# A change to a kernel

A Trainium2 kernel in Tile. Each change is traced through the code before it is run; then its result is given, and at the end why.

## The inputs

From the reference program:

~~~python
D_MODEL = 1024
BATCH = 1
SEQ = 512
DEPTH = 1
N_GROUPS_A = 8
GROUP_DIM_A = 64
WIDTH_A = N_GROUPS_A * GROUP_DIM_A
CHUNK = 128
N_HEADS_B = 8
HEAD_DIM_B = 64
WIDTH_B = N_HEADS_B * HEAD_DIM_B
MOBA_BLOCK = 256
MOBA_TOPK = 3
Q_BLOCK = 64
ROPE_THETA = 10000.0
D_FF = 2816
CONV_WIDTH = 3
DEEPNORM_ALPHA = (2.0 * DEPTH) ** 0.25
DEEPNORM_BETA = (8.0 * DEPTH) ** -0.25
LN_EPS = 1e-5
PROJ_WIDTH = 2 * WIDTH_A + 3 * WIDTH_B + 2 * D_MODEL
kernel_name = "hybrid_sgu_moba_convffn_deepnorm"
_first_inputs = setup_inputs
_narrow_inputs = setup_inputs
~~~

The reference program's inputs, by name, type and shape:

~~~text
x: float32 [1, 512, 1024]
w_in: float32 [1, 1024, 4608]
b_gate: float32 [1, 2048]
sgu_ln_g: float32 [1, 512]
sgu_ln_b: float32 [1, 512]
w_spatial: float32 [1, 8, 128, 128]
b_spatial: float32 [1, 8, 128]
w_branch_a: float32 [1, 512, 1024]
w_branch_b: float32 [1, 512, 1024]
w_out: float32 [1, 1024, 1024]
ln1_g: float32 [1, 1024]
ln1_b: float32 [1, 1024]
w_up: float32 [1, 1024, 5632]
conv_w: float32 [1, 3, 5632]
conv_b: float32 [1, 5632]
w_down: float32 [1, 2816, 1024]
ln2_g: float32 [1, 1024]
ln2_b: float32 [1, 1024]
~~~

## The kernel

This version passes the check below. Lines that stand in the diff are not repeated here, as marked.

~~~python
# ... lines 1 to 4 stand in the diff
from concourse import mybir
from concourse._compat import with_exitstack
from concourse.masks import make_identity
F32 = mybir.dt.float32
F32R = mybir.dt.float32r
AF = mybir.ActivationFunctionType
ALU = mybir.AluOpType
AX = mybir.AxisListType
P = 128
S = 512
TT = S // P
D = 1024
KT = D // P
W = 512
NG = 8
NH = 8
HD = 64
HP = NH // 2
FF = 2816
NP = FF // P
ALPHA = float(2.0 ** 0.25)
EPS = 1e-5
THETA = 10000.0
# ... lines 28 to 33 stand in the diff
C_OUT = C_BRANCH + 8
C_UP = C_OUT + 8
C_DOWN = C_UP + 2 * NP
N_CHUNKS = C_DOWN + 22
@with_exitstack
def decoder_layer(ctx: ExitStack, tc: tile.TileContext, wts, xT, x, rope, wsp, par, sgu_gb, ln_gb, out):
    nc = tc.nc
    ctx.enter_context(tc.manual_schedule())
    const = ctx.enter_context(tc.tile_pool(name="const", bufs=1))
    big = ctx.enter_context(tc.tile_pool(name="big", bufs=17))
    ring = ctx.enter_context(tc.tile_pool(name="ring", bufs=SPLIT_BUFS))
    raws = ctx.enter_context(tc.tile_pool(name="raws", bufs=RAW_BUFS))
# ... lines 46 to 72 stand in the diff
            i = state["split"]
            issue(i + 1)
            if i in resident:
                t = unit([P, 2, CH], F32R, f"res{i}")
                h, l = t[:, 0], t[:, 1]
            else:
                h = ring.tile([P, CH], F32R, tag="wh", name=f"wh{i}")
                l = ring.tile([P, CH], F32R, tag="wl", name=f"wl{i}")
            split(h, l, raw.pop(i))
            whl[i] = (h, l)
            state["split"] += 1
            issue(i + 1 + RAW_BUFS)
    def chunk(i, ahead=3):
        split_to(i + ahead)
        return whl.pop(i)
    def mm3(ps, wh, wl, ah, al, w_moving, start, stop):
        if w_moving:
            nc.tensor.matmul(ps, ah, wh, start=start, stop=False)
            nc.tensor.matmul(ps, ah, wl, start=False, stop=False)
            nc.tensor.matmul(ps, al, wh, start=False, stop=stop)
        else:
            nc.tensor.matmul(ps, wh, ah, start=start, stop=False)
            nc.tensor.matmul(ps, wh, al, start=False, stop=False)
            nc.tensor.matmul(ps, wl, ah, start=False, stop=stop)
    def hl_tiles(name, n):
        ts = [unit([P, 2, 2, 512], F32R, f"{name}{i}") for i in range(n)]
# ... lines 99 to 155 stand in the diff
        r = t2.tile([P, NH, HD], F32, tag="t2", name=f"{name}r{t}")
        m = t2.tile([P, NH, HD], F32, tag="t2", name=f"{name}m{t}")
        nc.vector.tensor_mul(m[:, :, 0:32], pv[:, :, 32:64], sinT[:, None, 0:32].to_broadcast([P, NH, 32]))
        nc.vector.tensor_mul(m[:, :, 32:64], pv[:, :, 0:32], sinT[:, None, 32:64].to_broadcast([P, NH, 32]))
# ... lines 160 to 284 stand in the diff
    mt, mh, ml = hl_tiles("m", KT // 2)
    for f in range(KT):
        h, l = chunk(C_BRANCH + f)
# ... lines 288 to 294 stand in the diff
            c = slice((4 + k) * P, (5 + k) * P)
            mm3(pb, h[:, c], l[:, c], ybh(k), ybl(k), False, k == 0, k == 3)
        nc.vector.tensor_mul(ga, pa, ga)
        nc.vector.tensor_mul(gb, pb, gb)
        nc.vector.tensor_add(ga, ga, gb)
        split(mh(f), ml(f), ga)
        if f == 2:
# ... lines 302 to 427 stand in the diff
def _tok_chunks(w):
    r = _rows(w, 512)
    nb, _, kt, _ = r.shape
    return r.reshape(nb, P, kt // 2, 2, 512).transpose(0, 2, 1, 3, 4).reshape(-1, P, CH)
def _feat_chunks(w):
    return _rows(w, P).reshape(-1, P, w.shape[0])
def _rope_tables():
    half = HD // 2
    inv = np.float32(THETA) ** (-np.arange(half, dtype=np.float32) / np.float32(half))
    ang = np.arange(S, dtype=np.float32)[:, None] * inv[None, :].astype(np.float32)
    cos, sin = np.cos(ang), np.sin(ang)
    cc = np.concatenate([cos, cos], 1)
    ss = np.concatenate([-sin, sin], 1)
    sc = np.float32(HD ** -0.5)
    t = np.stack([cc * sc, ss * sc, cc, ss]).astype(np.float32)
    return np.ascontiguousarray(t.reshape(4, TT, P, HD).transpose(2, 0, 1, 3))
def kernel(**inputs):
    import concourse.bacc as bacc
    from concourse.bass_utils import run_bass_kernel_spmd
    a = {k: np.asarray(v) for k, v in inputs.items()}
    w_in = a["w_in"][0]
    cuts = np.cumsum([0, W, W, W, W, W, D, D])
    uA, vA, qB, kB, vB, gA, gB = (w_in[:, cuts[i]:cuts[i + 1]] for i in range(7))
    up = a["w_up"][0]
    up = _feat_chunks(up).reshape(2, NP, P, CH).transpose(1, 0, 2, 3).reshape(-1, P, CH)
    br = np.concatenate([_feat_chunks(a["w_branch_a"][0]), _feat_chunks(a["w_branch_b"][0])], axis=2)
    wts = np.concatenate([_tok_chunks(kB), _tok_chunks(qB), _tok_chunks(vA), _tok_chunks(uA), _tok_chunks(vB),
                          _feat_chunks(gA), _feat_chunks(gB), br, _tok_chunks(a["w_out"][0]), up,
                          _tok_chunks(a["w_down"][0])])
    x = a["x"][0]
    col = lambda v: v.reshape(-1, P).T
    par = np.concatenate([col(a["b_gate"][0]), a["b_spatial"][0].T,
                          *(col(a["conv_w"][0, k]) for k in range(3)), col(a["conv_b"][0]),
                          np.zeros((P, 8), np.float32)], axis=1)
    feeds = {
        "wts": wts,
        "xT": x.T.reshape(KT, P, S).transpose(1, 0, 2),
        "x": x.reshape(TT, P, D).transpose(1, 0, 2),
        "rope": _rope_tables(),
        "wsp": a["w_spatial"][0].transpose(2, 0, 1),
        "par": par,
        "sgu_gb": np.concatenate([a["sgu_ln_g"][0], a["sgu_ln_b"][0]]),
        "ln_gb": np.stack([np.concatenate([a["ln1_g"][0], a["ln1_b"][0]]),
                           np.concatenate([a["ln2_g"][0], a["ln2_b"][0]])]),
    }
    feeds = {k: np.ascontiguousarray(v) for k, v in feeds.items()}
    nc = bacc.Bacc("TRN2", target_bir_lowering=False, num_devices=1)
    aps = [nc.dram_tensor(k, v.shape, mybir.dt.from_np(v.dtype), kind="ExternalInput").ap() for k, v in feeds.items()]
    o = nc.dram_tensor("y", (S, D), F32, kind="ExternalOutput").ap()
    with tile.TileContext(nc) as tc:
        decoder_layer(tc, *aps, o)
    r = run_bass_kernel_spmd(nc, [feeds], core_ids=[0])
    return r.results[0]["y"].reshape(1, S, D)
~~~

## The check

Each version is built for the chip and then run in the instruction-level simulator with its race detector on. The run must end, and the outputs must be finite and agree with the reference within bounds. A version can fail by a data race, a semaphore race, a deadlock, NaN or inf, wrong values, a read of memory that it has not written, or a refusal by the build. The simulator fills memory that was never written with NaN and refuses most reads of bytes that still belong to an earlier tile. Tile gives a tile its slot at its first write; tiles of one tag take their slots in the order in which the code first writes them, while other ready work may be reordered; a deadlock over slots is found when the kernel is built.

## Change 1, to the kernel above

~~~diff
--- before.py
+++ after.py
@@ -1,4 +1,6 @@
+from collections import deque
 from contextlib import ExitStack
+from functools import partial
 import numpy as np
 import concourse.bass as bass
 import concourse.tile as tile
@@ -28,6 +30,7 @@
 CH = 1024
 RAW_BUFS = 3
 SPLIT_BUFS = 3
+WAKE = 16
 N_TOK = 5
 C_GATE = 4 * N_TOK
 C_BRANCH = C_GATE + 16
@@ -46,27 +49,52 @@
     t4 = ctx.enter_context(tc.tile_pool(name="t4", bufs=4))
     t2 = ctx.enter_context(tc.tile_pool(name="t2", bufs=3))
     small = ctx.enter_context(tc.tile_pool(name="small", bufs=4))
-    pacc = ctx.enter_context(tc.tile_pool(name="pacc", bufs=4, space=bass.MemoryType.PSUM))
-    pw2 = ctx.enter_context(tc.tile_pool(name="pw2", bufs=2, space=bass.MemoryType.PSUM))
+    psum = ctx.enter_context(tc.tile_pool(name="psum", bufs=1, space=bass.MemoryType.PSUM))
     def unit(shape, dt, name):
         return big.tile(shape, dt, tag="u", name=name)
-    def acc(name):
-        return pacc.tile([P, 512], F32, tag="acc", name=name)
-    def w2(name):
-        return pw2.tile([P, 2, 512], F32, tag="w2", name=name)
+    def bank(i, name):
+        return psum.tile([P, 512], F32, tag=f"bank{i}", name=name)
     def f32(ap):
         return ap.bitcast(F32)
     def split(hi, lo, src):
         nc.scalar.activation(hi, src, AF.Copy)
         nc.vector.tensor_sub(lo, src, f32(hi))
+    fill = deque()
+    def tick(n=1):
+        for _ in range(min(n, len(fill))):
+            fill.popleft()()
+    def flush():
+        tick(len(fill))
+    prm = const.tile([P, 208], F32, name="prm")
+    bg = prm[:, 0:16]
+    bs = prm[:, 16:24]
+    cw = prm[:, 24:24 + 132].rearrange("p (k f) -> p k f", k=3)
+    cb = prm[:, 156:200]
+    lnp = const.tile([P, 2, D], F32, name="lnp")
+    tabs = unit([P, 2, 4, 4, 64], F32, "tabs")
+    sgb = tabs[:, 1].rearrange("p a b c -> p (a b c)")
+    wt = unit([P, 2, NG, P], F32, "wt")
     raw, whl = {}, {}
     state = {"dma": 0, "split": 0}
-    resident = set(range(C_OUT + 4, C_OUT + 8)) | set(range(N_CHUNKS - 4, N_CHUNKS))
+    resident = set(range(C_OUT + 4, C_OUT + 8)) | {C_UP + 3} | set(range(N_CHUNKS - 4, N_CHUNKS))
+    with_chunk = {
+        5: lambda: nc.sync.dma_start(tabs[:, 0], rope),
+        8: lambda: nc.sync.dma_start(sgb, sgu_gb.partition_broadcast(P)),
+        9: lambda: nc.sync.dma_start(wt[:, 0], wsp),
+        10: lambda: nc.sync.dma_start(prm, par),
+    }
     def issue(n):
         while state["dma"] < min(n, N_CHUNKS):
             i = state["dma"]
             raw[i] = raws.tile([P, CH], F32, tag="raw", name=f"raw{i}")
-            nc.sync.dma_start(raw[i], wts[i])
+            if i == 0:
+                for kk in range(2):
+                    c = slice(kk * 512, (kk + 1) * 512)
+                    nc.sync.dma_start(raw[i][:, c], wts[i][:, c])
+            else:
+                nc.sync.dma_start(raw[i], wts[i])
+            if i in with_chunk:
+                with_chunk[i]()
             state["dma"] += 1
     def split_to(n):
         while state["split"] < min(n, N_CHUNKS):
@@ -99,57 +127,70 @@
         hi = lambda k: ts[k // 2][:, k % 2, 0]
         lo = lambda k: ts[k // 2][:, k % 2, 1]
         return ts, hi, lo
-    xs, xh, xl = hl_tiles("xT", KT // 2)
-    xraw = []
-    for i in range(KT // 2):
-        r = t4.tile([P, 2, 512], F32, tag="t4", name=f"xr{i}")
-        nc.scalar.dma_start(r, xT[:, 2 * i:2 * i + 2])
-        xraw.append(r)
-    issue(RAW_BUFS)
     ident = const.tile([P, P], F32, name="ident")
     make_identity(nc, ident)
+    wake = bank(7, "wake")
+    for i in range(WAKE):
+        nc.tensor.matmul(wake[:, 0:P], ident, ident, start=True, stop=True)
+    xs, xh, xl = hl_tiles("xT", KT // 2)
+    xraw = [t4.tile([P, 2, 512], F32, tag="t4", name=f"xr{i}") for i in range(KT // 2)]
+    nc.scalar.dma_start(xraw[0][:, 0], xT[:, 0])
+    issue(1)
+    nc.scalar.dma_start(xraw[0][:, 1], xT[:, 1])
+    for i in range(1, KT // 2):
+        nc.sync.dma_start(xraw[i], xT[:, 2 * i:2 * i + 2])
+        issue(min(i + 1, RAW_BUFS))
+    issue(RAW_BUFS)
     mask = const.tile([P, P], F32, name="mask")
     nc.gpsimd.memset(mask, 0.0)
     nc.gpsimd.affine_select(mask, mask, pattern=[[-1, P]], compare_op=ALU.is_ge, fill=-3.0e38,
                             base=0, channel_multiplier=1)
     mhalf = const.tile([P, TT], F32, name="mhalf")
     nc.gpsimd.memset(mhalf, -0.5)
-    tabs = unit([P, 2, 4, 4, 64], F32, "tabs")
-    nc.gpsimd.dma_start(tabs[:, 0], rope)
-    nc.gpsimd.dma_start(tabs[:, 1].rearrange("p a b c -> p (a b c)"), sgu_gb.partition_broadcast(P))
-    sgb = tabs[:, 1].rearrange("p a b c -> p (a b c)")
-    wt = unit([P, 2, NG, P], F32, "wt")
-    nc.gpsimd.dma_start(wt[:, 0], wsp)
-    prm = const.tile([P, 208], F32, name="prm")
-    nc.gpsimd.dma_start(prm, par)
-    bg = prm[:, 0:16]
-    bs = prm[:, 16:24]
-    cw = prm[:, 24:24 + 132].rearrange("p (k f) -> p k f", k=3)
-    cb = prm[:, 156:200]
-    lnp = const.tile([P, 2, D], F32, name="lnp")
-    nc.gpsimd.affine_select(wt[:, 1], wt[:, 0], pattern=[[0, NG], [1, P]], compare_op=ALU.is_ge, fill=0.0,
-                            base=0, channel_multiplier=-1)
-    def proj_block(b, banks):
+    def first_splits():
+        h = ring.tile([P, CH], F32R, tag="wh", name="wh0")
+        l = ring.tile([P, CH], F32R, tag="wl", name="wl0")
+        r = raw.pop(0)
+        for kk in range(2):
+            c = slice(kk * 512, (kk + 1) * 512)
+            nc.scalar.activation(xh(kk), xraw[0][:, kk], AF.Copy)
+            nc.vector.tensor_copy(h[:, c], r[:, c])
+            nc.vector.tensor_sub(l[:, c], r[:, c], f32(h[:, c]))
+            nc.vector.tensor_sub(xl(kk), xraw[0][:, kk], f32(xh(kk)))
+        whl[0] = (h, l)
+        state["split"] = 1
+        issue(1 + RAW_BUFS)
+    def proj_block(b, banks, hooks, done=None):
         for j in range(4):
             if b == 0:
                 if j == 0:
-                    split(xs[0][:, :, 0], xs[0][:, :, 1], xraw[0])
-                    split_to(1)
-                    split(xs[1][:, :, 0], xs[1][:, :, 1], xraw[1])
-                elif j + 1 < 4:
+                    first_splits()
+                if j + 1 < 4:
                     split(xs[j + 1][:, :, 0], xs[j + 1][:, :, 1], xraw[j + 1])
-            h, l = chunk(4 * b + j)
-            for kk in range(2):
+            h, l = chunk(4 * b + j, 2 if b == 0 and j < 2 else 3)
+            if j in hooks:
+                hooks[j]()
+            tok = lambda t: slice(t * P, (t + 1) * P)
+            wc = lambda kk: slice(kk * 512, (kk + 1) * 512)
+            if b == 0 and j == 0:
+                for a, w in ((xh, h), (xh, l), (xl, h)):
+                    for t in range(TT):
+                        nc.tensor.matmul(banks[t], a(0)[:, tok(t)], w[:, wc(0)], start=(a is xh and w is h), stop=False)
+            for i in range(2 * TT):
+                kk, t = (i // TT, i % TT) if j < 3 else (i % 2, i // 2)
                 k = 2 * j + kk
-                for t in range(TT):
-                    tok = slice(t * P, (t + 1) * P)
-                    mm3(banks[t], h[:, kk * 512:(kk + 1) * 512], l[:, kk * 512:(kk + 1) * 512],
-                        xh(k)[:, tok], xl(k)[:, tok], True, k == 0, k == KT - 1)
-    def acc_banks(name):
-        return [acc(f"{name}{t}") for t in range(TT)]
-    def w2_banks(name):
-        a, b = w2(name + "a"), w2(name + "b")
-        return [a[:, 0], a[:, 1], b[:, 0], b[:, 1]]
+                if b == 0 and k == 0:
+                    continue
+                mm3(banks[t], h[:, wc(kk)], l[:, wc(kk)], xh(k)[:, tok(t)], xl(k)[:, tok(t)], True,
+                    k == 0, k == KT - 1)
+                tick()
+                if k == KT - 1 and done:
+                    done(t)
+        flush()
+    def whole(banks):
+        return [((ps, 0, 512),) for ps in banks]
+    def banks_of(name, ids):
+        return [bank(i, f"{name}{t}") for t, i in enumerate(ids)]
     def rope_tile(ps, t, which, name):
         cosT, sinT = tabs[:, 0, 2 * which, t], tabs[:, 0, 2 * which + 1, t]
         pv = ps.rearrange("p (h d) -> p h d", h=NH)
@@ -160,125 +201,161 @@
         nc.vector.tensor_mul(r, pv, cosT[:, None, :].to_broadcast([P, NH, HD]))
         nc.vector.tensor_add(r, r, m)
         return r
-    def head_transpose(r, t, ps, dst):
+    def head_transpose(r, t, b, name, dst):
         rv = r.rearrange("p (a s) d -> p a (s d)", a=HP)
-        pv = ps.rearrange("p (a k) -> p a k", a=HP)
-        for hp in range(HP):
-            nc.tensor.transpose(pv[:, hp], rv[:, hp], ident)
-        nc.scalar.activation(dst[:, :, t * P:(t + 1) * P], pv, AF.Copy)
-    kb = acc_banks("k")
-    proj_block(0, kb)
-    kT = unit([P, HP, S], F32, "kT")
-    for t in range(TT):
-        r = rope_tile(kb[t], t, 1, "k")
-        head_transpose(r, t, acc(f"kt{t}"), kT)
-    qb = w2_banks("q")
-    proj_block(1, qb)
-    qT = unit([P, HP, S], F32, "qT")
-    for t in range(TT):
-        r = rope_tile(qb[t], t, 0, "q")
-        head_transpose(r, t, acc(f"qt{t}"), qT)
-    va = acc_banks("va")
-    proj_block(2, va)
-    vg = unit([P, TT, W], F32, "vg")
-    mv = small.tile([P, TT, 2], F32, tag="mv", name="mvA")
-    rs = small.tile([P, TT], F32, tag="rs", name="rsA")
-    for t in range(TT):
-        nc.scalar.activation(vg[:, t], va[t], AF.Gelu)
-        st = small.tile([P, 6], F32, tag="st", name=f"stA{t}")
-        nc.vector.bn_stats(st, vg[:, t])
-        nc.vector.bn_aggr(mv[:, t], st)
-    nc.vector.tensor_scalar(rs, mv[:, :, 1], EPS, None, op0=ALU.add)
-    nc.gpsimd.tensor_tensor(rs, rs, mhalf, op=ALU.pow)
-    for t in range(TT):
-        nc.vector.scalar_tensor_tensor(vg[:, t], vg[:, t], mv[:, t, 0:1], sgb[:, 0:W], op0=ALU.subtract, op1=ALU.mult)
-        nc.vector.scalar_tensor_tensor(vg[:, t], vg[:, t], rs[:, t:t + 1], sgb[:, W:2 * W], op0=ALU.mult, op1=ALU.add)
-    ua = w2_banks("ua")
-    proj_block(3, ua)
-    u = unit([P, TT, W], F32, "u")
-    for t in range(TT):
-        nc.scalar.activation(u[:, t], ua[t], AF.Gelu)
-    vb = acc_banks("vb")
-    proj_block(4, vb)
-    v = unit([P, TT, W], F32, "v")
-    for t in range(TT):
-        nc.scalar.activation(v[:, t], vb[t], AF.Copy)
-    for half in range(2):
-        ps = w2(f"sg{half}")
-        for i in range(4):
-            g = 4 * half + i
-            o = ps[:, i // 2, (i % 2) * 256:(i % 2) * 256 + 256].rearrange("p (c d) -> p c d", c=TT)
-            nc.tensor.matmul(o, wt[:, 1, g], vg[:, :, g * 64:(g + 1) * 64], start=True, stop=True)
-        for i in range(4):
-            g = 4 * half + i
-            o = ps[:, i // 2, (i % 2) * 256:(i % 2) * 256 + 256].rearrange("p (c d) -> p c d", c=TT)
-            uu = u[:, :, g * 64:(g + 1) * 64]
-            nc.vector.scalar_tensor_tensor(uu, o, bs[:, g:g + 1], uu, op0=ALU.add, op1=ALU.mult)
-    ya, yah, yal = hl_tiles("yA", 2)
-    for i in range(2):
-        ps = w2(f"yt{i}")
-        for a in range(2):
-            for t in range(TT):
-                nc.tensor.transpose(ps[:, a, t * P:(t + 1) * P], u[:, t, (2 * i + a) * P:(2 * i + a + 1) * P], ident)
-        split(ya[i][:, :, 0], ya[i][:, :, 1], ps)
-    gt = [unit([P, 4, 512], F32, f"gt{i}") for i in range(4)]
-    yb, ybh, ybl = hl_tiles("yB", 2)
+        got = {}
+        def one(hp):
+            if hp == 0:
+                got["ps"] = bank(b, name).rearrange("p (a k) -> p a k", a=HP)
+            nc.tensor.transpose(got["ps"][:, hp], rv[:, hp], ident)
+            if hp == HP - 1:
+                nc.scalar.activation(dst[:, :, t * P:(t + 1) * P], got["ps"], AF.Copy)
+        fill.extend(partial(one, hp) for hp in range(HP))
+    def rope_hooks(src, which, name, dst, b0):
+        r = {}
+        def ropes(ts):
+            for t in ts:
+                r[t] = rope_tile(src[t], t, which, name)
+        def transposes(ts):
+            for t in ts:
+                head_transpose(r[t], t, b0 + t % 2, f"{name}t{t}", dst)
+        def hook2():
+            flush()
+            ropes((2, 3))
+        return {0: lambda: ropes((0, 1)), 1: lambda: transposes((0, 1)), 2: hook2, 3: lambda: transposes((2, 3))}
     units = [(hp, t) for hp in range(HP) for t in range(TT)]
-    live = {}
-    Y = {}
-    def qk(n):
+    live, Y = {}, {}
+    def qk(n, b0):
         hp, t = units[n]
         N = (t + 1) * P
-        sc = w2(f"s{n}")
-        for s in range(2):
+        sc = [bank(b0 + s, f"s{n}_{s}") for s in range(2)]
+        nm = small.tile([P, 2], F32, tag="nm", name=f"nm{n}")
+        sm = small.tile([P, 2], F32, tag="sm", name=f"sm{n}")
+        pr = t4.tile([P, 2, 512], F32, tag="t4", name=f"p{n}")
+        def head(s):
             hs = slice(s * 64, s * 64 + 64)
-            nc.tensor.matmul(sc[:, s, :N], qT[hs, hp, t * P:(t + 1) * P], kT[hs, hp, :N], start=True, stop=True)
-        nc.vector.tensor_add(sc[:, :, N - P:N], sc[:, :, N - P:N], mask[:, None, :].to_broadcast([P, 2, P]))
-        nm = small.tile([P, 2], F32, tag="nm", name=f"nm{n}")
-        nc.vector.tensor_reduce(nm, sc[:, :, :N], axis=AX.X, op=ALU.max, negate=True)
-        pr = t4.tile([P, 2, 512], F32, tag="t4", name=f"p{n}")
-        sm = small.tile([P, 2], F32, tag="sm", name=f"sm{n}")
-        for s in range(2):
-            nc.scalar.activation(pr[:, s, :N], sc[:, s, :N], AF.Exp, bias=nm[:, s:s + 1], accum_out=sm[:, s:s + 1])
-        rc = small.tile([P, 2], F32, tag="rc", name=f"rc{n}")
-        nc.vector.reciprocal(rc, sm)
-        for s in range(2):
-            nc.vector.tensor_scalar(pr[:, s, :N], pr[:, s, :N], rc[:, s:s + 1], None, op0=ALU.mult)
-        live[n] = pr
-    def pt(n):
+            nc.tensor.matmul(sc[s][:, :N], qT[hs, hp, t * P:(t + 1) * P], kT[hs, hp, :N], start=True, stop=True)
+            nc.vector.tensor_add(sc[s][:, N - P:N], sc[s][:, N - P:N], mask)
+            nc.vector.tensor_reduce(nm[:, s:s + 1], sc[s][:, :N], axis=AX.X, op=ALU.max, negate=True)
+            nc.scalar.activation(pr[:, s, :N], sc[s][:, :N], AF.Exp, bias=nm[:, s:s + 1], accum_out=sm[:, s:s + 1])
+            if s == 1:
+                rc = small.tile([P, 2], F32, tag="rc", name=f"rc{n}")
+                nc.vector.reciprocal(rc, sm)
+                for i in range(2):
+                    nc.vector.tensor_scalar(pr[:, i, :N], pr[:, i, :N], rc[:, i:i + 1], None, op0=ALU.mult)
+                live[n] = pr
+        return [partial(head, 0), partial(head, 1)]
+    def pt(n, b0):
         hp, t = units[n]
         N = (t + 1) * P
-        pr = live.pop(n)
-        ps = w2(f"tp{n}")
-        for s in range(2):
-            for k in range(t + 1):
-                nc.tensor.transpose(ps[:, s, k * P:(k + 1) * P], pr[:, s, k * P:(k + 1) * P], ident)
-        tr = t4.tile([P, 2, 512], F32, tag="t4", name=f"pt{n}")
-        nc.scalar.activation(tr[:, :, :N], ps[:, :, :N], AF.Copy)
-        live[n] = tr
+        got = {}
+        def one(k):
+            if k == 0:
+                got["ps"] = [bank(b0 + s, f"tp{n}_{s}") for s in range(2)]
+            ps, pr = got["ps"], live[n]
+            for s in range(2):
+                nc.tensor.transpose(ps[s][:, k * P:(k + 1) * P], pr[:, s, k * P:(k + 1) * P], ident)
+            if k == t:
+                tr = t4.tile([P, 2, 512], F32, tag="t4", name=f"pt{n}")
+                for s in range(2):
+                    nc.scalar.activation(tr[:, s, :N], ps[s][:, :N], AF.Copy)
+                live[n] = tr
+        return [partial(one, k) for k in range(t + 1)]
     def av(n):
         hp, t = units[n]
-        tr = live.pop(n)
-        if t == 0:
-            Y[hp] = acc(f"Y{hp}")
-        for k in range(t + 1):
+        def one(k):
+            if t == 0:
+                Y[hp] = bank(2 + hp % 2, f"Y{hp}")
+            tr = live[n]
             for s in range(2):
                 nc.tensor.matmul(Y[hp][s * 64:s * 64 + 64, t * P:(t + 1) * P],
                                  v[:, k, (2 * hp + s) * 64:(2 * hp + s) * 64 + 64], tr[:, s, k * P:(k + 1) * P],
                                  start=(k == 0), stop=(k == t))
-        if t == TT - 1:
-            split(ybh(hp), ybl(hp), Y.pop(hp))
-    qk(0)
+            if k == t:
+                live.pop(n)
+                if t == TT - 1:
+                    split(ybh(hp), ybl(hp), Y.pop(hp))
+        return [partial(one, k) for k in range(t + 1)]
+    kb = banks_of("k", (0, 1, 2, 3))
+    proj_block(0, kb, {})
+    kT = unit([P, HP, S], F32, "kT")
+    qb = banks_of("q", (4, 5, 6, 7))
+    proj_block(1, qb, rope_hooks(kb, 1, "k", kT, 0))
+    nc.gpsimd.affine_select(wt[:, 1], wt[:, 0], pattern=[[0, NG], [1, P]], compare_op=ALU.is_ge, fill=0.0,
+                            base=0, channel_multiplier=-1)
+    qT = unit([P, HP, S], F32, "qT")
+    va = banks_of("va", (2, 3, 0, 1))
+    proj_block(2, va, rope_hooks(qb, 0, "q", qT, 4))
+    vg = unit([P, TT, W], F32, "vg")
+    def v_norm():
+        mv = small.tile([P, TT, 2], F32, tag="mv", name="mvA")
+        rs = small.tile([P, TT], F32, tag="rs", name="rsA")
+        for t in range(TT):
+            nc.scalar.activation(vg[:, t], va[t], AF.Gelu)
+            st = small.tile([P, 6], F32, tag="st", name=f"stA{t}")
+            nc.vector.bn_stats(st, vg[:, t])
+            nc.vector.bn_aggr(mv[:, t], st)
+        nc.vector.tensor_scalar(rs, mv[:, :, 1], EPS, None, op0=ALU.add)
+        nc.gpsimd.tensor_tensor(rs, rs, mhalf, op=ALU.pow)
+        for t in range(TT):
+            nc.vector.scalar_tensor_tensor(vg[:, t], vg[:, t], mv[:, t, 0:1], sgb[:, 0:W],
+                                           op0=ALU.subtract, op1=ALU.mult)
+            nc.vector.scalar_tensor_tensor(vg[:, t], vg[:, t], rs[:, t:t + 1], sgb[:, W:2 * W],
+                                           op0=ALU.mult, op1=ALU.add)
+    ua = banks_of("ua", (6, 7, 4, 5))
+    proj_block(3, ua, {0: v_norm, 1: lambda: fill.extend(qk(0, 0)),
+                       2: lambda: fill.extend(pt(0, 2) + qk(1, 0))})
+    u = unit([P, TT, W], F32, "u")
+    ya, yah, yal = hl_tiles("yA", 2)
+    def u_gelu():
+        for t in range(TT):
+            nc.scalar.activation(u[:, t], ua[t], AF.Gelu)
+    def mix(i):
+        ps = bank((6, 7, 4, 5)[i], f"sg{i}")
+        for a in range(2):
+            g = 2 * i + a
+            o = ps[:, a * 256:(a + 1) * 256].rearrange("p (c d) -> p c d", c=TT)
+            nc.tensor.matmul(o, wt[:, 1, g], vg[:, :, g * 64:(g + 1) * 64], start=True, stop=True)
+        for a in range(2):
+            g = 2 * i + a
+            o = ps[:, a * 256:(a + 1) * 256].rearrange("p (c d) -> p c d", c=TT)
+            uu = u[:, :, g * 64:(g + 1) * 64]
+            nc.vector.scalar_tensor_tensor(uu, o, bs[:, g:g + 1], uu, op0=ALU.add, op1=ALU.mult)
+    yt = {}
+    def ya_transpose(k, half):
+        if half == 0:
+            yt[k] = bank((4, 5, 6, 7)[k], f"yt{k}")
+        for t in (2 * half, 2 * half + 1):
+            nc.tensor.transpose(yt[k][:, t * P:(t + 1) * P], u[:, t, k * P:(k + 1) * P], ident)
+        if half == 1:
+            split(yah(k), yal(k), yt.pop(k))
+    vb = banks_of("vb", (2, 3, 0, 1))
+    v = unit([P, TT, W], F32, "v")
+    def v_copy(t):
+        if t < 2:
+            nc.vector.tensor_copy(v[:, t], vb[t])
+        else:
+            nc.scalar.activation(v[:, t], vb[t], AF.Copy)
+    proj_block(4, vb, {0: u_gelu, 1: lambda: fill.extend(partial(mix, i) for i in range(4)),
+                       2: lambda: fill.extend(partial(ya_transpose, i // 2, i % 2) for i in range(8))}, v_copy)
+    gt = [unit([P, 4, 512], F32, f"gt{i}") for i in range(4)]
+    yb, ybh, ybl = hl_tiles("yB", 2)
     for n in range(16):
         h, l = chunk(C_GATE + n)
-        ps = acc(f"g{n}")
+        ps = bank(n % 2, f"g{n}")
+        slots = [[] for _ in range(KT)]
+        if n + 2 < 16:
+            for i, f in enumerate(qk(n + 2, 4)):
+                slots[i].append(f)
+        if n + 1 < 16:
+            for i, f in enumerate(pt(n + 1, 6)):
+                slots[2 + i].append(f)
+        for i, f in enumerate(av(n)):
+            slots[2 + i].append(f)
         for k in range(KT):
-            if k == 3:
-                pt(n)
-            if k == 5 and n + 1 < 16:
-                qk(n + 1)
             mm3(ps, h[:, k * P:(k + 1) * P], l[:, k * P:(k + 1) * P], xh(k), xl(k), False, k == 0, k == KT - 1)
-        av(n)
+            for f in slots[k]:
+                f()
         nc.scalar.activation(gt[n // 4][:, n % 4], ps, AF.Identity, bias=bg[:, n:n + 1])
     xres = unit([P, 2, D], F32, "x01"), unit([P, 2, D], F32, "x23")
     xt = lambda t: xres[t // 2][:, t % 2]
@@ -288,7 +365,7 @@
         ga, gb = gt[f // 4][:, f % 4], gt[2 + f // 4][:, f % 4]
         nc.scalar.activation(ga, ga, AF.Sigmoid)
         nc.scalar.activation(gb, gb, AF.Sigmoid)
-        pa, pb = acc(f"ba{f}"), acc(f"bb{f}")
+        pa, pb = bank(4 + 2 * (f % 2), f"ba{f}"), bank(5 + 2 * (f % 2), f"bb{f}")
         for k in range(4):
             mm3(pa, h[:, k * P:(k + 1) * P], l[:, k * P:(k + 1) * P], yah(k), yal(k), False, k == 0, k == 3)
         for k in range(4):
@@ -302,126 +379,149 @@
             for i in range(2):
                 nc.gpsimd.dma_start(xres[i], x[:, 2 * i:2 * i + 2])
             nc.gpsimd.dma_start(lnp.rearrange("p a d -> p (a d)"), ln_gb[0].partition_broadcast(P))
-    def tok_half(first, n_k, banks, ah, al, k0=0):
+    def tok_half(first, n_k, banks, ah, al, stop=True):
         for j in range(n_k // 2):
             h, l = chunk(first + j)
-            for kk in range(2):
-                k = k0 + 2 * j + kk
-                c = slice(kk * 512, (kk + 1) * 512)
-                for t in range(TT):
-                    tok = slice(t * P, (t + 1) * P)
-                    yield (k, t, h[:, c], l[:, c], ah(k)[:, tok], al(k)[:, tok], banks[t])
-    def residual(t, ps, half):
-        c = slice(half * 512, (half + 1) * 512)
-        nc.vector.scalar_tensor_tensor(xt(t)[:, c], xt(t)[:, c], ALPHA, ps, op0=ALU.mult, op1=ALU.add)
-    def stats(t, half, st):
-        nc.vector.bn_stats(st[:, half], xt(t)[:, half * 512:(half + 1) * 512])
-    def norm(t, st, i):
+            for i in range(2 * TT):
+                kk, t = (i // TT, i % TT) if 2 * j + 2 < n_k else (i % 2, i // 2)
+                k = 2 * j + kk
+                tok = slice(t * P, (t + 1) * P)
+                for ps, lo, hi in banks[t]:
+                    c = slice(kk * 512 + lo, kk * 512 + hi)
+                    mm3(ps, h[:, c], l[:, c], ah(k)[:, tok], al(k)[:, tok], True, k == 0, stop and k == n_k - 1)
+                tick()
+    def residual(t, ps, lo, hi):
+        nc.vector.scalar_tensor_tensor(xt(t)[:, lo:hi], xt(t)[:, lo:hi], ALPHA, ps, op0=ALU.mult, op1=ALU.add)
+    def stats(t, st, i, lo, hi):
+        nc.vector.bn_stats(st[:, i], xt(t)[:, lo:hi])
+    def norm(t, st, i, quick):
         mv = small.tile([P, 2], F32, tag="mvl", name=f"mv{i}{t}")
         rs = small.tile([P, 1], F32, tag="rsl", name=f"rs{i}{t}")
         nc.vector.bn_aggr(mv, st.rearrange("p a b -> p (a b)"))
         nc.vector.tensor_scalar(rs, mv[:, 1:2], EPS, None, op0=ALU.add)
         nc.gpsimd.tensor_tensor(rs, rs, mhalf[:, 0:1], op=ALU.pow)
-        for half in range(2):
-            c = slice(half * 512, (half + 1) * 512)
+        halves = slice(0, 512), slice(512, 1024)
+        for c in halves:
             nc.vector.scalar_tensor_tensor(xt(t)[:, c], xt(t)[:, c], mv[:, 0:1], lnp[:, 0, c],
                                            op0=ALU.subtract, op1=ALU.mult)
-        for half in range(2):
-            c = slice(half * 512, (half + 1) * 512)
-            nc.vector.scalar_tensor_tensor(xt(t)[:, c], xt(t)[:, c], rs, lnp[:, 1, c],
-                                           op0=ALU.mult, op1=ALU.add)
-    b0 = w2_banks("o0")
-    for k, t, h, l, ah, al, ps in tok_half(C_OUT, KT, b0, mh, ml):
-        mm3(ps, h, l, ah, al, True, k == 0, k == KT - 1)
+        for c in halves:
+            if quick:
+                nc.vector.scalar_tensor_tensor(xt(t)[:, c], xt(t)[:, c], rs, lnp[:, 1, c], op0=ALU.mult, op1=ALU.add)
+            else:
+                nc.scalar.activation(xt(t)[:, c], xt(t)[:, c], AF.Copy, scale=rs)
+                nc.gpsimd.tensor_add(xt(t)[:, c], xt(t)[:, c], lnp[:, 1, c])
+    b0 = banks_of("o0", (0, 1, 2, 3))
+    tok_half(C_OUT, KT, whole(b0), mh, ml)
     split_to(C_OUT + 8)
     sts = [small.tile([P, 2, 6], F32, tag="sts", name=f"st1{t}") for t in range(TT)]
     for t in range(TT):
-        residual(t, b0[t], 0)
-        stats(t, 0, sts[t])
+        residual(t, b0[t], 0, 512)
+        stats(t, sts[t], 0, 0, 512)
     res = [whl.pop(C_OUT + 4 + j) for j in range(4)]
     x1, x1h, x1l = hl_tiles("x1T", KT // 2)
     def x1_transpose(t):
         tok = slice(t * P, (t + 1) * P)
-        ps = w2(f"xt{t}")
-        pv = ps.rearrange("p a (b k) -> p (a b) k", b=4)
-        for k in range(KT):
-            nc.tensor.transpose(pv[:, k], xt(t)[:, k * P:(k + 1) * P], ident)
-        for i in range(KT // 2):
-            split(x1[i][:, :, 0, tok], x1[i][:, :, 1, tok], pv[:, 2 * i:2 * i + 2])
+        got = {}
+        def one(k):
+            if k % 4 == 0:
+                got["ps"] = bank(2 * (t % 2) + k // 4, f"xt{t}_{k // 4}").rearrange("p (b k) -> p b k", b=4)
+            nc.tensor.transpose(got["ps"][:, k % 4], xt(t)[:, k * P:(k + 1) * P], ident)
+            if k % 2 == 1:
+                i = k // 2
+                split(x1[i][:, :, 0, tok], x1[i][:, :, 1, tok], got["ps"][:, k % 4 - 1:k % 4 + 1])
+        fill.extend(partial(one, k) for k in range(KT))
     for t in range(TT):
         tok = slice(t * P, (t + 1) * P)
-        ps = acc(f"o1{t}")
+        ps = bank(4 + t, f"o1{t}")
+        if t >= 2:
+            x1_transpose(t - 2)
         for k in range(KT):
             h, l = res[k // 2]
             c = slice((k % 2) * 512, (k % 2) * 512 + 512)
             mm3(ps, h[:, c], l[:, c], mh(k)[:, tok], ml(k)[:, tok], True, k == 0, k == KT - 1)
-            if k == KT - 1 and t > 0:
-                x1_transpose(t - 1)
-        residual(t, ps, 1)
-        stats(t, 1, sts[t])
-        norm(t, sts[t], 0)
+            tick()
+        flush()
+        residual(t, ps, 512, 1024)
+        stats(t, sts[t], 1, 512, 1024)
+        norm(t, sts[t], 0, t == TT - 1)
+        if t < 3:
+            split_to(C_UP + 1 + t)
     ft, fh, fl = hl_tiles("f", NP // 2)
     def conv_ffn_tail(j, ps):
         ac = t4.tile([P, 2, 512], F32, tag="t4", name=f"cv{j}")
         for s in range(2):
             f = s * NP + j
-            nc.scalar.activation(ac[:, s], ps[:, s], AF.Identity, bias=cb[:, f:f + 1], scale=cw[:, 2, f:f + 1])
+            nc.scalar.activation(ac[:, s], ps[s], AF.Identity, bias=cb[:, f:f + 1], scale=cw[:, 2, f:f + 1])
         for s in range(2):
             f = s * NP + j
             for tap, sh in ((1, 1), (0, 2)):
-                nc.vector.scalar_tensor_tensor(ac[:, s, sh:], ps[:, s, :S - sh], cw[:, tap, f:f + 1], ac[:, s, sh:],
+                nc.vector.scalar_tensor_tensor(ac[:, s, sh:], ps[s][:, :S - sh], cw[:, tap, f:f + 1], ac[:, s, sh:],
                                                op0=ALU.mult, op1=ALU.add)
         nc.scalar.activation(ac[:, 0], ac[:, 0], AF.Gelu)
         nc.vector.tensor_mul(ac[:, 1], ac[:, 0], ac[:, 1])
         split(fh(j), fl(j), ac[:, 1])
-    for j in range(NP):
-        ps = w2(f"up{j}")
-        if j == 0:
-            ha, hg = chunk(C_UP, 3), chunk(C_UP + 1, 2)
-            for s, (h, l) in enumerate((ha, hg)):
-                for k in range(KT):
-                    c = slice(k * P, (k + 1) * P)
-                    mm3(ps[:, s, :384], h[:, c], l[:, c], x1h(k)[:, :384], x1l(k)[:, :384], False, k == 0, k == KT - 1)
-            x1_transpose(TT - 1)
-            for s, (h, l) in enumerate((ha, hg)):
-                for k in range(KT):
-                    c = slice(k * P, (k + 1) * P)
-                    mm3(ps[:, s, 384:], h[:, c], l[:, c], x1h(k)[:, 384:], x1l(k)[:, 384:], False, k == 0, k == KT - 1)
-        else:
+    def up_banks(j):
+        b = (4, 6, 0, 2)[j % 4]
+        return [bank(b + s, f"up{j}_{s}") for s in range(2)]
+    def up_part(ps, h, l, lo, hi):
+        for k in range(KT):
+            c = slice(k * P, (k + 1) * P)
+            mm3(ps[:, lo:hi], h[:, c], l[:, c], x1h(k)[:, lo:hi], x1l(k)[:, lo:hi], False, k == 0, k == KT - 1)
+            tick()
+    split_to(C_UP + 4)
+    first = [whl.pop(C_UP + i) for i in range(4)]
+    up01 = [up_banks(0), up_banks(1)]
+    for part in range(2):
+        for j in range(2):
+            if part == 0:
+                x1_transpose(2 + j)
             for s in range(2):
-                h, l = chunk(C_UP + 2 * j + s)
-                for k in range(KT):
-                    c = slice(k * P, (k + 1) * P)
-                    mm3(ps[:, s], h[:, c], l[:, c], x1h(k), x1l(k), False, k == 0, k == KT - 1)
-                if s == 0:
-                    conv_ffn_tail(j - 1, prev)
+                up_part(up01[j][s], *first[2 * j + s], part * 256, part * 256 + 256)
+            flush()
+            if part == 1 and j == 0:
+                conv_ffn_tail(0, up01[0])
+    prev = up01[1]
+    for j in range(2, NP):
+        ps = up_banks(j)
+        for s in range(2):
+            up_part(ps[s], *chunk(C_UP + 2 * j + s), 0, S)
+            if s == 0:
+                conv_ffn_tail(j - 1, prev)
         prev = ps
+    split_to(C_DOWN + 2)
     conv_ffn_tail(NP - 1, prev)
     nc.gpsimd.dma_start(lnp.rearrange("p a d -> p (a d)"), ln_gb[1].partition_broadcast(P))
-    b0 = acc_banks("d0")
-    for k, t, h, l, ah, al, ps in tok_half(C_DOWN, NP, b0, fh, fl):
-        mm3(ps, h, l, ah, al, True, k == 0, k == NP - 1)
+    b0 = banks_of("d0", (0, 1, 2, 3))
+    tok_half(C_DOWN, NP, whole(b0), fh, fl)
     split_to(C_DOWN + 13)
-    sts = [small.tile([P, 2, 6], F32, tag="sts", name=f"st2{t}") for t in range(TT)]
+    sts = [small.tile([P, 4, 6], F32, tag="sts2", name=f"st2{t}") for t in range(TT)]
     for t in range(TT):
-        residual(t, b0[t], 0)
-        stats(t, 0, sts[t])
-    b1 = w2_banks("d1")
-    for k, t, h, l, ah, al, ps in tok_half(C_DOWN + 11, NP - 8, b1, fh, fl):
-        mm3(ps, h, l, ah, al, True, k == 0, False)
+        residual(t, b0[t], 0, 512)
+        for i in range(2):
+            stats(t, sts[t], i, 256 * i, 256 * i + 256)
+    b1 = whole(banks_of("d1", (4, 5, 6)))
+    b1.append(((bank(7, "d13")[:, 0:256], 0, 256), (bank(0, "d14")[:, 0:256], 256, 512)))
+    tok_half(C_DOWN + 11, NP - 8, b1, fh, fl, False)
     split_to(N_CHUNKS)
     res = [whl.pop(N_CHUNKS - 4 + j) for j in range(4)]
     for t in range(TT):
         tok = slice(t * P, (t + 1) * P)
-        for j in range(8):
-            k = NP - 8 + j
-            h, l = res[j // 2]
-            c = slice((j % 2) * 512, (j % 2) * 512 + 512)
-            mm3(b1[t], h[:, c], l[:, c], fh(k)[:, tok], fl(k)[:, tok], True, False, j == 7)
-        residual(t, b1[t], 1)
-        stats(t, 1, sts[t])
-        norm(t, sts[t], 1)
-        nc.sync.dma_start(out[t * P:(t + 1) * P, :], xt(t))
+        for ps, lo, hi in b1[t]:
+            for j in range(8):
+                k = NP - 8 + j
+                h, l = res[j // 2]
+                c = slice((j % 2) * 512 + lo, (j % 2) * 512 + hi)
+                mm3(ps, h[:, c], l[:, c], fh(k)[:, tok], fl(k)[:, tok], True, False, j == 7)
+            residual(t, ps, 512 + lo, 512 + hi)
+            for i in range(2 + lo // 256, 2 + hi // 256):
+                stats(t, sts[t], i, 256 * i, 256 * i + 256)
+        norm(t, sts[t], 1, t == TT - 1)
+        if t < TT - 1:
+            nc.sync.dma_start(out[t * P:(t + 1) * P, :], xt(t))
+        else:
+            for i, eng in enumerate((nc.sync, nc.scalar)):
+                c = slice(i * 512, i * 512 + 512)
+                eng.dma_start(out[t * P:(t + 1) * P, c], xt(t)[:, c])
 def _rows(w, cols):
     K, n = w.shape
     return np.ascontiguousarray(w.reshape(K // P, P, n // cols, cols).transpose(2, 1, 0, 3))
~~~

### Trace

1. The hunks, in order.
- Imports of `deque` and `partial`; `WAKE = 16`.
- PSUM: `pacc` (4 banks) and `pw2` (2 x 2 banks) become `psum`, tags `bank0`..`bank7`, `bufs=1`.
- A `fill` queue with `tick`/`flush`; `prm`, `lnp`, `tabs`, `wt` are named earlier, and three of them plus `sgb` are loaded through `with_chunk`; `C_UP + 3` becomes resident; chunk 0 loads in two halves.
- Wake matmuls in bank 7; `first_splits`; a reordered `proj_block` with hooks.
- Rope, attention, SGU and gate loop use filler closures and fixed banks.
- Branch banks; `tok_half`; a norm using ScalarE and GpSimd; FFN start in 256-token parts; down projection with `sts2` and a split last bank.

2. PSUM space: 8 tags x 1 slot x 2 KiB is 16 KiB per partition, which the Trainium skill's PSUM page gives as 8 banks. Exactly full. Each `[P, 512]` F32 tile is one bank.

3. SBUF sum, needed because it is tight: const 512+512+832+8192+32 = 10080; big 17 x 8192 = 139264; ring 6 x 4096 = 24576; raws 12288; t4 16384; t2 6144; the sum is 208736. `small` holds nine old tags at about 1280 bytes and `sts2` adds 4 x 96 = 384, giving about 210400. The skill's SBUF page gives about 208 KiB = 212992 usable, so it fits.

4. Are the moved loads issued before they are read? Splitting chunk i calls `issue(i + 1 + RAW_BUFS)`. `chunk(3, 3)` splits through 5, so chunks 0..8 are issued: `tabs[:, 0]` (with 5) and `sgb` (with 8) precede the ropes in block 1. Chunk 7 splits through 9 and issues 0..12, so `wsp` (9) and `par` (10) precede the `affine_select` after block 1. Every writer uses the name that the reader uses.

5. First trips of block 0. `first_splits` writes `xh(0..1)`, `xl(0..1)`, `h`, `l` and sets split to 1, having popped `raw[0]`; both of its halves were loaded. `chunk(0, 2)` splits 1; `chunk(1, 2)` splits 2; `chunk(2, 3)` splits 3 and 4. Live ring entries are then 2, 3, 4: three slots, with 1's matmuls already written. `xs[1]`, `xs[2]`, `xs[3]` are split at j = 0, 1, 2, each one trip before use. For k = 0 the order is hh for four banks with `start=True`, then hl, lh without it; the later loop skips k = 0. At j = 3 the order becomes t-major, each bank still closing at k = 7. Sums are complete.

6. Do the t2 slots deadlock? `ropes((0, 1))` first-writes m0, r0, m1, r1 into three slots: r1 reuses m0 after its add. `hook2` flushes the transposes of r0 and r1 before m2, r2, m3, r3. The 8 queued transposes also drain in the 8 ticks of j = 1. No cycle.

7. Bank reuse in the projections. k holds 0..3, q holds 4..7 (bank 7 after `wake`, which nothing reads later). kt0/kt1 take 0/1 after ropes 0/1; kt2/kt3 repeat them. va takes 2, 3, 0, 1 after kb[2], kb[3], kt2, kt3 have been read. qt uses 4/5; ua takes 6, 7, 4, 5 after those. `qk(0, 0)` takes 0/1 at j = 1, after `v_norm` at j = 0 read va; `pt(0, 2)` takes 2/3; `qk(1, 0)` takes 0/1 again after s0's Exp. vb 2, 3, 0, 1 follows the final flush. In block 4, `u_gelu` reads ua at j = 0, four `mix` calls take 6, 7, 4, 5 at j = 1, and eight half-transposes take 4..7 at j = 2. Each old tile's last access is written before the next first write.

8. SGU values: `mix(k)` covers g = 2k, 2k+1, columns k·128..k·128+127 of `u`, exactly the columns that `ya_transpose(k, ...)` reads; all mixes precede any transpose. `v_copy(t)` runs after k = 7 of bank t. Closed by `if k == KT - 1 and done`.

9. Gate loop, n = 0: gate bank 0; `qk(2, 4)` in slots 0, 1; `pt(1, 6)` and `av(0)` from slot 2. `live[0]` is pt0 from block 3, `live[1]` is p1. Middle, n = 7: qk 9, pt 8, av 7. Last, n = 15: only av 15, and Y3 is split from bank 3. `pt` has at most 4 pieces, slots 2..5, within 8. t4: at most p(n+2), p(n+1), pt(n+1), pt(n): four slots, with p(n+1) and pt(n) finished before p(n+3). No slot cycle.

10. Could Y accumulation lose a partial sum? A start clears bits over the bank in the written quadrants, per the skill. Within one (t, s) group only that group starts there; s = 0 and s = 1 lie in different quadrants; earlier t columns are already finished. Their data stays.

11. Big slots, tag `u`, 17. During gates: xs 4, kT, qT, yA 2, v, gt 4, yB 2 = 15. At the out stage: m 4, xres 2, resident 4, x1 4, `C_UP + 3` = 15. End of FFN: f 11, x1 4, xres 2 = 17; `C_UP + 3` is last read in part 1, long before f fills. Down: f 11, xres 2, resident 4 = 17, after x1's last read. Exact, but no excess.

12. FFN start: `first` holds `C_UP`..`C_UP + 2` in three ring slots and `C_UP + 3` in `u`; no further split until j = 2, after both parts. x1 tokens 0..255 are transposed during out t = 2, 3; part 0 reads those while t = 2, 3 are transposed into banks 0..3 and flushed. Part 1's start in bank 4 clears bits only; columns 0..255 are complete. Conv tails then read the full bank. Banks (4, 6, 0, 2) repeat after four j, tails lag one.

13. Down stage: d0 0..3 after up18/up19; d1 4, 5, 6, 7 after up20/up21; d14 in bank 0 follows d0[0]'s residual. Token 3's two 256-column groups sit in different banks, each with its own start and stop. Stats indices 0, 1 then 2, 3 fill all of `sts2` before `bn_aggr`.

14. New operands: GpSimd `tensor_add` works on SBUF only. `activation(..., AF.Copy, scale=rs)` takes a `[P, 1]` scale in SBUF; the skill says scale may be a per-partition pointer. GpSimd touches no PSUM. The add of `mask` has one PSUM input. The output's two final DMAs cover disjoint halves.

15. Weighing: no fault is found on the printed lines. The riskiest new access is the single-slot bank reuse, especially banks 4..7 through `mix` and `ya_transpose`; `flush()` at the end of `proj_block` and the program-order reads close it. The `Copy` with a pointer scale leaves a small build risk. The forecast is a pass.

Verdict before the run: it passes the check (chance of passing: 86 in 100).

### Result

The version passed the check.

## Why change 1 passed

A near version read memory that it had not written, or went out of bounds:

~~~text
RuntimeError: Attempt to read data for sbuf tensor wt_84 (id: 9) accessed memory that's uninitialized
~~~

From that version to this one (the hunks that bear on the fault; 6 others are left out):

~~~diff
--- before.py
+++ after.py
@@ -277,9 +279,9 @@
     kb = banks_of("k", (0, 1, 2, 3))
     proj_block(0, kb, {})
-    nc.gpsimd.affine_select(wt[:, 1], wt[:, 0], pattern=[[0, NG], [1, P]], compare_op=ALU.is_ge, fill=0.0,
-                            base=0, channel_multiplier=-1)
     kT = unit([P, HP, S], F32, "kT")
     qb = banks_of("q", (4, 5, 6, 7))
     proj_block(1, qb, rope_hooks(kb, 1, "k", kT, 0))
+    nc.gpsimd.affine_select(wt[:, 1], wt[:, 0], pattern=[[0, NG], [1, P]], compare_op=ALU.is_ge, fill=0.0,
+                            base=0, channel_multiplier=-1)
     qT = unit([P, HP, S], F32, "qT")
     va = banks_of("va", (2, 3, 0, 1))
~~~

The easiest place to break was the move of the `wsp` load out of its old spot into `with_chunk[9]`. `wt[:, 0]` is now written only when `issue` reaches chunk 9, and `issue` runs from inside `split_to`.

In block 0, `chunk(3, 3)` splits through chunk 5 and calls `issue(9)`, so chunks 0 to 8 are issued and `wsp` is not. In block 1, `chunk(7, 3)` splits through chunk 9 and calls `issue(13)`, so chunks 0 to 12 are issued, with `wsp` (9) and `par` (10) among them. The `nc.gpsimd.affine_select(wt[:, 1], wt[:, 0], ...)` stands after `proj_block(1, ...)`, so its read follows the write in code order and is made to wait for it.

The near version had the same `affine_select` after `proj_block(0, kb, {})`, before any write of `wt[:, 0]`. For this read a dependency is drawn only on an earlier write, so nothing held the read back, and the simulator reported uninitialized memory in `wt_84`. The printed hunk moves the `affine_select` and nothing else; the other 6 hunks are left out as not bearing on the fault.

The deciding rule, that a read must follow in code order the call that issues its load, comes from the code and the message. The pass shows nothing about the chip.

The trace in hindsight. The forecast was right. Step 4 decided it: it counted chunks 0 to 8 issued after block 0 and 0 to 12 after block 1, and placed the `affine_select` after block 1; both counts hold on recounting. Step 15 ranked bank reuse as the riskiest access, whereas the near run failed at the load order that step 4 had closed. The result settles step 15's doubt about `AF.Copy` with a pointer scale, which step 14 had stated without doubt: the build took it and the simulated values agreed. No step rested on left-out lines.

To carry over. When a load is moved into a prefetch hook tied to a chunk number, compute the highest chunk issued at each reader's place in the code and check that the reader stands after it.
